# A change to a kernel

A Trainium2 kernel in raw Bass. Each change is traced through the code before it is run; then its result is given, and at the end why.

## The inputs

From the reference program:

~~~python
D_MODEL = 1024
BATCH = 1
SEQ = 256
DEPTH = 2
DEC_BATCH = 8
DEC_SEQ = 4
PAST_LEN = 2048
PAGE_SIZE = 128
N_META = 16
POOL_WINDOWS = (2, 4, 8, 16)
N_POOL_GROUPS = len(POOL_WINDOWS)
POOL_GROUP = D_MODEL // N_POOL_GROUPS
POOL_CTX = max(POOL_WINDOWS) - 1
CONV_WIDTH = 31
CONV_CTX = CONV_WIDTH - 1
D_FF = ((8 * D_MODEL // 3 + 255) // 256) * 256
N_EXPERTS = 8
TOP_K = 2
N_POOL_LAYERS = (DEPTH + 1) // 2
N_CONV_LAYERS = DEPTH // 2
DEEPNORM_ALPHA = float((2 * DEPTH) ** 0.25)
DEEPNORM_BETA = float((8 * DEPTH) ** -0.25)
LN_EPS = 1e-5
kernel_name = "hybrid_pool_conformer_deepnorm_moe_step"
_drawn_inputs = setup_inputs
def setup_inputs(seed: int = 0) -> dict:
    key = jax.random.key(seed)
    ks = jax.random.split(key, 32)
    n = lambda k, shape, s: jax.random.normal(k, shape, jnp.float32) * s
    D, F, E = D_MODEL, D_FF, N_EXPERTS
    NP, NC = N_POOL_LAYERS, N_CONV_LAYERS
    return {
        "x_prompt": n(ks[0], (BATCH, SEQ, D), 1.0),
        "x_sample": n(ks[1], (DEC_BATCH, DEC_SEQ, D), 1.0),
        "state_pool": n(ks[2], (NP, DEC_BATCH, POOL_CTX, D), 1.0),
        "state_conv": n(ks[3], (NC, DEC_BATCH, CONV_CTX, D), 0.5),
        "meta": n(ks[4], (N_META, D), 1.0),
        "pool_w": n(ks[5], (NP, N_POOL_GROUPS, POOL_GROUP, POOL_GROUP), DEEPNORM_BETA * POOL_GROUP ** -0.5),
        "pool_scale": 1.0 + n(ks[6], (NP, D), 0.1),
        "conv_w1": n(ks[7], (NC, D, 2 * D), D ** -0.5),
        "conv_b1": n(ks[8], (NC, 2 * D), 0.02),
        "conv_dw": n(ks[9], (NC, CONV_WIDTH, D), CONV_WIDTH ** -0.5),
        "conv_dw_b": n(ks[10], (NC, D), 0.02),
        "conv_ln_g": 1.0 + n(ks[11], (NC, D), 0.05),
        "conv_ln_b": n(ks[12], (NC, D), 0.02),
        "conv_w2": n(ks[13], (NC, D, D), DEEPNORM_BETA * D ** -0.5),
        "conv_b2": n(ks[14], (NC, D), 0.02),
        "ln_mix_g": 1.0 + n(ks[15], (DEPTH, D), 0.05),
        "ln_mix_b": n(ks[16], (DEPTH, D), 0.02),
        "ln_ffn_g": 1.0 + n(ks[17], (DEPTH, D), 0.05),
        "ln_ffn_b": n(ks[18], (DEPTH, D), 0.02),
        "ffn_w_gate": n(ks[19], (NP, D, F), D ** -0.5),
        "ffn_w_up": n(ks[20], (NP, D, F), D ** -0.5),
        "ffn_w_down": n(ks[21], (NP, F, D), DEEPNORM_BETA * F ** -0.5),
        "moe_router": n(ks[22], (NC, D, E), D ** -0.5),
        "moe_w_gate": n(ks[23], (NC, E, D, F), D ** -0.5),
        "moe_w_up": n(ks[24], (NC, E, D, F), D ** -0.5),
        "moe_w_down": n(ks[25], (NC, E, F, D), DEEPNORM_BETA * F ** -0.5),
    }
def setup_inputs(seed=0):
    import zlib
    import numpy as np
    out = dict(_drawn_inputs(seed))
    spreads = {}
    factors = {'conv_b1': 2.691,
     'conv_dw_b': 3.008,
     'conv_ln_g': 2.682,
     'conv_ln_b': 10.099,
     'conv_b2': 4.054}
    for name, (base, spread) in spreads.items():
        noise = np.random.default_rng([zlib.crc32(name.encode()), seed]).standard_normal(out[name].shape)
        drawn = base * np.exp(spread * noise) if base else spread * noise
        out[name] = __import__('jax').numpy.asarray(drawn.astype(out[name].dtype))
    for name, factor in factors.items():
        out[name] = (out[name] * factor).astype(out[name].dtype)
    return out
~~~

## The kernel

This version passes the check below. Parts that the changes do not touch are left out, as marked.

~~~python
from contextlib import ExitStack
import concourse.bass as bass
from concourse import mybir
F32 = mybir.dt.float32
F32R = mybir.dt.float32r
I32 = mybir.dt.int32
U32 = mybir.dt.uint32
ALU = mybir.AluOpType
ACT = mybir.ActivationFunctionType
AX = mybir.AxisListType
P = 128
RAW = 11
# ... lines 13 to 16 left out
def build_trunk(nc, x_prompt, x_sample, state_pool, state_conv, meta, pool_w, pool_scale, conv_w1,
# ... lines 18 to 21 left out
    D = x_prompt.shape[2]
    KC = D // P
    SEQ = x_prompt.shape[1]
    SB, ST_ = x_sample.shape[:2]
# ... lines 26 to 29 left out
    F = ffn_w_gate.shape[2]
    E = moe_router.shape[2]
    NPR = META + SEQ
    NS = SB * ST_
    NT = NPR + NS
    NM = SEQ + NS
    ALPHA = float(4) ** 0.25
    HALF = D // 2
    TW = 256
    TR = 2
    NJ = F // TW
    FC = F // P
    IN_ROWS = (P, P, NT - 2 * P)
    OUT_ROWS = (P, P, NM - 2 * P)
# ... lines 44 to 50 left out
    NB = NJ // 2 + 1
    BW = 2 * TW
# ... lines 53 to 65 left out
    with ExitStack() as ctx:
# ... lines 67 to 73 left out
        def const(name, shape, dt=F32):
            n = 4
            for s in shape[1:]:
                n *= s
            t = at(name, shape, dt, place[0])
            place[0] += (n + 31) // 32 * 32
            return t
# ... lines 81 to 83 left out
        ident = const("ident", [P, P])
        mean_mat = const("mean_mat", [P, P])
        ones = const("ones", [P, P])
        before = const("before", [P, P])
        slot_no = const("slot_no", [P, P])
        vec = const("vec", [P, 104 + KC * TAPS])
        eps = const("eps", [P, 1])
        router = const("router", [P, KC, E])
        logits = const("logits", [P, 3, E])
        top_v = const("top_v", [P, 3, 8])
        top_i = const("top_i", [P, 3, 8], U32)
        top_f = const("top_f", [P, 3, 2])
        prob = const("prob", [P, 3, 4])
# ... lines 97 to 106 stand in the diff
        std3 = const("std3", [P, 5])
        work = place[0]
        end = 229368
        def area(name, shape, dt, offset):
            n = 4
            for s in shape[1:]:
                n *= s
            assert work + offset + n <= end, (name, work + offset + n - end)
            return at(name, shape, dt, work + offset)
        XB = KC * NT * 4
        zT = area("zT", [P, KC, NT], F32, 0)
        x_hi = area("x_hi", [P, KC, NT], F32R, XB)
        x_lo = area("x_lo", [P, KC, NT], F32R, 2 * XB)
        A3 = 3 * XB
        PEXT = PCTX + NPR + SB * (PCTX + ST_)
        pext = area("pext", [P, KC, PEXT], F32, A3)
        dT = area("dT", [P, KC, NT], F32, A3 + KC * PEXT * 4)
# ... lines 124 to 140 left out
        uext = area("uext", [P, KC, UEXT], F32, A3)
        A4 = A3 + KC * UEXT * 4
        cacc = area("cacc", [P, KC, NM], F32, A4)
        unat = area("unat", [32, 2, D], F32, XB)
# ... lines 145 to 147 left out
        uc_hi = area("uc_hi", [P, NPE, UW], F32R, A4 + KC * NM * 4)
        uc_lo = area("uc_lo", [P, NPE, UW], F32R, A4 + KC * NM * 4 + NPE * UW * 4)
        sconv = at("sconv", [P, 2, D], F32, slot(4))
        prod = at("prod", [P, KC * SB * CCTX], F32, slot(4))
        st_t = at("st_t", [P, KC, CCTX * SB], F32, slot(5))
        cs = at("cs", [P, KC, NS], F32, slot(10))
        dw_lo = at("dw_lo", [P, TAPS, NPE], F32, slot(10) + 1024)
        dw_hi = at("dw_hi", [P, TAPS, NPE], F32R, slot(10) + 1536)
        diag_at = [(slot(8), slot(9)), (slot(6), slot(7)), (slot(4), slot(5))]
        diag_h = [at(f"diag_h{i}", [P, 2048], F32R, hi_at) for i, (hi_at, lo_at) in enumerate(diag_at)]
# ... lines 158 to 164 stand in the diff
        g_row = area("g_row", [P, D], F32, M0 + 4096)
        b_row = area("b_row", [P, D], F32, M0 + 8192)
        y_rows = area("y_rows", [P, D], F32, M0 + 12288)
# ... lines 168 to 173 stand in the diff
        ht_lo = area("ht_lo", [P, 2 * TR, P], F32R, M1 + 14336)
        yy = area("yy", [P, D], F32, 0)
        xg_rows = area("xg_rows", [P, D], F32, 4096)
        row_in = area("row_in", [P, E], U32, 8192)
        row_out = area("row_out", [P, E], U32, 8224)
        row_ys = area("row_ys", [P, 1], U32, 8256)
        row_f = area("row_f", [P, E], F32, 8288)
# ... lines 181 to 187 stand in the diff
        def sem(name):
            return ctx.enter_context(nc.semaphore(name))
        raw_landed = [sem(f"raw_landed{i}") for i in range(RAW)]
# ... lines 191 to 202 left out
        consts_ready = sem("consts_ready")
# ... lines 204 to 209 left out
        pool_step = sem("pool_step")
# ... lines 211 to 218 left out
        var_done = sem("var_done")
# ... lines 220 to 249 left out
        placed = sem("placed")
# ... lines 251 to 253 left out
        sel_ready = sem("sel_ready")
# ... lines 255 to 258 left out
        sums_loaded = sem("sums_loaded")
        rows_found = sem("rows_found")
        in_ready = sem("in_ready")
# ... lines 262 to 268 left out
        rows_ready = sem("rows_ready")
        last_stats = sem("last_stats")
# ... lines 271 to 276 stand in the diff
        xg_lo_done = sem("xg_lo_done")
        h_turned = sem("h_turned")
# ... lines 279 to 322 left out
        A_IN = 5
        A_CONV = A_IN + len(CONV_JOBS)
# ... lines 325 to 331 stand in the diff
        U_BANKS = (6, 7, 0, 1)
        Z_BEFORE = (0, KC, 2 * KC, 2 * KC)
# ... lines 334 to 346 left out
        def _(sp):
# ... lines 348 to 351 left out
            def load_vectors():
                rows = [(pool_scale[0:1], 1), (conv_b1[0:1], 2), (conv_dw_b[0:1], 1), (conv_ln_g[0:1], 1),
# ... lines 354 to 364 left out
            sp.dma_start(xin[META:P, 0, :], x_prompt[0, 0:P - META, :]).then_inc(x_landed[0], 16)
            sp.dma_start(xin[:, 1, :], x_prompt[0, P - META:2 * P - META, :]).then_inc(x_landed[1], 16)
            sp.dma_start(xin[META:META + NS, 2, :], x_sample.rearrange("b t d -> (b t) d")).then_inc(x_landed[2], 16)
# ... lines 368 to 384 left out
            def expert_tile(e, j):
                b = max(k for k in range(NB) if FIRST[k] <= j)
                at_tile = j - FIRST[b]
                if at_tile < 2 * halves(b):
                    w = (moe_w_gate, moe_w_up)[at_tile // halves(b)]
                    if b == NB - 1:
                        r0, rows, view = 0, D, wide
                    else:
                        r0, rows, view = at_tile % 2 * HALF, HALF, quad
                    cols = slice(b * BW, min((b + 1) * BW, F))
# ... lines 395 to 403 left out
            sp.dma_start(new_pool_prompt[0, 0], x_prompt[0, SEQ - PCTX:SEQ, :]).then_inc(stored, 16)
# ... lines 405 to 417 left out
            def load_sums():
                for i in range(3):
                    n = OUT_ROWS[i]
                    sp.dma_start(acc[0:n, i, :], sums_dram[P * i:P * i + n, :]).then_inc(sums_loaded, 16)
            def store_y(k):
                for i in range(3):
# ... lines 424 to 426 left out
                    else:
                        sp.dma_start(y_sample.rearrange("b t d -> (b t) d"), acc[0:NS, i, :]).then_inc(y_stored, 16)
# ... lines 429 to 478 left out
        def _(pool):
            pool.memset(ident[:], 0.0).then_inc(pool_step, 1)
            pool.wait_ge(pool_step, 1)
            pool.affine_select(out=ident[:], in_=ident[:], compare_op=ALU.not_equal, fill=1.0, base=0,
                               pattern=[[-1, P]], channel_multiplier=1).then_inc(consts_ready, 1)
            pool.memset(mean_mat[:], 1.0 / D).then_inc(consts_ready, 1)
            pool.memset(pext[:, :, 0:PCTX], 0.0).then_inc(ctx_zeroed, 1)
            pool.memset(eps[:], LN_EPS).then_inc(consts_ready, 1)
            pool.iota(slot_no[:], pattern=[[1, P]], base=0, channel_multiplier=0,
                      allow_small_or_imprecise_dtypes=True).then_inc(consts_ready, 1)
            pool.memset(ones[:], 1.0).then_inc(consts_ready, 1)
            pool.memset(before[:], 1.0).then_inc(pool_step, 1)
            pool.wait_ge(pool_step, 2)
            pool.affine_select(out=before[:], in_=before[:], compare_op=ALU.is_ge, fill=0.0, base=-1,
# ... lines 493 to 506 stand in the diff
            rows = bass.IndirectOffsetOnAxis
            def fetch(n, e):
                pool.indirect_dma_start(xg_rows[:], None, rows_dram, rows(row_in[:, e:e + 1], 0)).then_inc(xg_landed, 16)
            def add(n, e):
# ... lines 511 to 520 stand in the diff
                if e == 2:
                    pool.wait_ge(sums_stored, 64)
                    pool.wait_ge(out_ready, 1)
                elif e > 2:
                    pool.wait_ge(added, 16 * (e - 2))
                if e > 1:
                    add(e - 2, e - 2)
            pool.wait_ge(added, 16 * (E - 2))
            add(E - 2, E - 2)
            pool.wait_ge(added, 16 * (E - 1))
            pool.wait_ge(rows_stored, 48)
            pool.indirect_dma_start(z_rows[:], None, sums_dram, rows(row_out[:, E - 1:E], 0)).then_inc(z_landed, 16)
# ... lines 533 to 536 left out
            pool.indirect_dma_start(y_prompt[0], rows(row_out[:, E - 1:E], 0), y_rows[:], None,
                                    bounds_check=SEQ - 1, oob_is_err=False).then_inc(y_placed, 16)
            pool.indirect_dma_start(y_sample.rearrange("b t d -> (b t) d"), rows(row_ys[:], 0), y_rows[:], None,
                                    bounds_check=NS - 1, oob_is_err=False).then_inc(y_placed, 16)
# ... lines 541 to 547 stand in the diff
                        fetch(r * E + e, e)
                        if e:
                            pool.wait_ge(added, r * (16 * E) + 16 * (e - 1))
                            add(r * E + (e - 1), e - 1)
# ... lines 552 to 558 stand in the diff
            act.dma_start(xin[0:META, 2, :], x_prompt[0, 2 * P - META:SEQ, :]).then_inc(x_landed[2], 16)
            act.dma_start(spool[0:SB * PCTX, :], state_pool[0].rearrange("b j d -> (b j) d")).then_inc(spool_landed, 16)
            def hi(t, n=None):
# ... lines 562 to 571 left out
            for job, (i, half) in enumerate(IN_JOBS):
# ... lines 573 to 601 left out
            def norm(L, following, tile=None):
# ... lines 603 to 609 left out
                act.wait_ge(var_done, L + 1)
# ... lines 611 to 639 left out
            def diagonals(j, first, end):
                q, k0, k1 = DIAGS[j]
                n = k1 - k0
                for m in range(first, min(end, 2 * n)):
                    k, cols = k0 + m % n, slice(m % n * P, (m % n + 1) * P)
# ... lines 645 to 731 left out
            for k, (i, half) in enumerate(X_JOBS):
                n = OUT_ROWS[i]
                act.wait_ge(turned, T_XJ + k + 1)
                cols = slice(half * HALF, (half + 1) * HALF)
                act.copy(xn[0:n, i, cols], ps[(3 + k) % 8][0:n, :]).then_inc(rows_copied, 1)
            act.wait_ge(gap_ready, 1)
            act.activation(prob[:, :, 1:2], prob[:, :, 0:1], ACT.Exp).then_inc(exp_done, 1)
# ... lines 739 to 753 left out
            def one_expert(r, first, side, last):
# ... lines 755 to 757 left out
                kept = last and isinstance(r, int)
# ... lines 759 to 762 left out
                def silu(j):
                    w = halves(j) * TW
                    act.wait_ge(tile_used, t0 + (T_MOE + gate_end(j) + 1))
                    act.wait_ge(h_done, n * NB + (FC + j))
                    act.activation(sgn[:, 0:w], ps[(j + 1) % 2][:, 0:w], ACT.Silu).then_inc(silu_done, 1)
                def turn_evac(j):
                    k = halves(j) * TR
                    act.wait_ge(h_turned, n * NB + (j + 1))
# ... lines 771 to 803 left out
                for k in range(2):
                    act.activation(yy[:, k * HALF:(k + 1) * HALF], ps[6 + k][:, :], ACT.Copy,
                                   scale=share[:, bass.ds(first + side, 1)]).then_inc(yy_done, 1)
# ... lines 807 to 831 left out
        def _(pe):
            pe.wait_ge(consts_ready, N_CONSTS)
# ... lines 834 to 847 left out
            def keep_busy(count, bank=7):
                for _ in range(count):
                    pe.matmul(ps[bank][:, 0:P], mean_mat[:], mean_mat[:], start=True, stop=True)
# ... lines 851 to 885 left out
            def norm(L):
# ... lines 887 to 904 left out
                last.then_inc(var_done, 1)
                keep_busy(KEEP_BUSY, 3 if L == 0 else 7)
            def feature_block(banks, n, t, blocks, x_base=None):
                wh, wl = wide(w_hi[t % HIGH]), wide(w_lo[raw_slot(t)])
                for c in range(KC):
                    if x_base is not None:
                        pe.wait_ge(xlo_done, x_base + c + 1)
                    for bank, s in zip(banks, blocks):
                        cols = slice(s * P, (s + 1) * P)
# ... lines 914 to 933 left out
            for i in range(NJ):
# ... lines 935 to 938 left out
                for s in range(TR):
                    for c in range(KC):
                        cols = slice(c * P, (c + 1) * P)
# ... lines 942 to 968 left out
            for j, (q, k0, k1) in enumerate(DIAGS):
# ... lines 970 to 983 left out
                for k in range(k0, k1):
                    cols = slice((k - k0) * P, (k - k0 + 1) * P)
# ... lines 986 to 1007 left out
            for k, (i, half) in enumerate(X_JOBS):
# ... lines 1009 to 1015 left out
                n = OUT_ROWS[i]
# ... lines 1017 to 1021 left out
            keep_busy(4, bank=1)
            pe.wait_ge(mask_ready, 1)
            for i in range(3):
                for k in range(i + 1):
                    n = OUT_ROWS[k]
                    last = pe.matmul(ps[1][:, i * E:(i + 1) * E], (before if k == i else ones)[0:n, :], taken[0:n, k, :],
                              start=(k == 0), stop=(k == i))
            last.then_inc(placed, 1)
            for k in range(3):
                n = OUT_ROWS[k]
                last = pe.matmul(ps[2][:, 0:E], ones[0:n, :], taken[0:n, k, :], start=(k == 0), stop=(k == 2))
# ... lines 1033 to 1043 stand in the diff
                pe.wait_ge(xg_landed, 16 * g + 16)
                for half in range(2):
                    for c in range(4):
# ... lines 1047 to 1049 left out
            def one_expert(r, first, side, last):
# ... lines 1051 to 1053 left out
                def rows_block(bank, j, g):
# ... lines 1055 to 1068 left out
                def turn_h(j):
                    pe.wait_ge(h_done, n * NB + (FC + j + 1))
                    if j >= 2:
                        pe.wait_ge(ht_lo_done, n * NB + (j - 1))
# ... lines 1073 to 1075 left out
                def down(j, g):
                    pe.wait_ge(ht_lo_done, n * NB + (j + 1))
                    for i in range(halves(j)):
# ... lines 1079 to 1084 left out
                        for s, half in steps:
                            cols = slice(half * HALF, (half + 1) * HALF)
# ... lines 1087 to 1093 left out
                for j in range(NB):
# ... lines 1095 to 1098 left out
                    pe.wait_ge(silu_done, n * NB + (FC + max(0, j - 1)))
# ... lines 1100 to 1102 left out
                    pe.wait_ge(h_done, n * NB + (FC + max(0, j - 1)))
# ... lines 1104 to 1108 left out
                turn_h(NB - 1)
                if not last:
                    gather_turn(n + 1)
                down(NB - 1, TE - 1)
            def one_pass(r):
# ... lines 1114 to 1117 left out
                else:
                    with pe.Fori(0, E // 2 - 1) as d:
                        for side in range(2):
# ... lines 1121 to 1130 stand in the diff
            with pe.If(largest > P):
                with pe.Fori(1, 3) as r:
                    for k in range(len(FINDS)):
# ... lines 1134 to 1137 left out
        def _(dve):
# ... lines 1139 to 1143 left out
            def lo(t, n=None):
                dve.wait_ge(hi_ready, t + 1 if n is None else n * TE + (t + 1))
                dve.tensor_tensor(w_lo[raw_slot(t)][:], raw[raw_slot(t)][:], w_hi[t % HIGH][:],
                                  ALU.subtract).then_inc(split_ready, 1)
            for job, (i, half) in enumerate(IN_JOBS):
# ... lines 1149 to 1152 left out
                elif half == 0 and i == 2:
                    dve.wait_ge(turned, job + 1)
                    dve.tensor_copy(pext[:, 0:4, PCTX + 2 * P:PCTX + NPR], src[:, :, 0:META])
                    for c in range(4):
                        last = dve.tensor_copy(pext_s[:, c, :, PCTX:PCTX + ST_],
                                               src[:, c, META:META + NS].rearrange("p (b j) -> p b j", b=SB))
# ... lines 1159 to 1164 stand in the diff
                    dve.wait_ge(pooled, c + 1)
                    dve.scalar_tensor_tensor(out=zT[:, c, :], in0=ps[c][:, 0:NT], scalar=v(V_SCALE + c),
                                             in1=zT[:, c, :], op0=ALU.mult, op1=ALU.add).then_inc(z_done, 1)
            dve.wait_ge(evac_v, 3)
            dve.wait_ge(ctx_zeroed, 1)
            for g, w in enumerate(WINDOWS):
# ... lines 1171 to 1201 left out
            def norm(L):
# ... lines 1203 to 1210 left out
                for c in range(KC):
                    dve.tensor_tensor(z(c), z(c), ps[0][:, 0:n], ALU.subtract).then_inc(xc_done, 1)
# ... lines 1213 to 1226 left out
                for c in range(KC):
                    dve.scalar_tensor_tensor(out=z(c), in0=z(c), scalar=v(g + c), in1=rs[:, 0:n],
                                             op0=ALU.mult, op1=ALU.mult).then_inc(yg_done, 1)
# ... lines 1230 to 1235 left out
            dve.scalar_tensor_tensor(out=vec[:, V_B2:V_B2 + KC], in0=vec[:, V_FB:V_FB + KC], scalar=ALPHA,
                                     in1=vec[:, V_B2:V_B2 + KC], op0=ALU.mult, op1=ALU.add).then_inc(gains_ready, 1)
            norm(0)
            def state_products(t):
                m = CCTX - t
                first = st_t[:, 0, t * SB:t * SB + 1]
                rows = bass.AP(tensor=first.tensor, offset=first.offset,
# ... lines 1243 to 1251 left out
            for i in range(NJ):
                lo(2 * i + 2)
                lo(2 * i + 3)
                if i == 0:
                    dve.wait_ge(turned, T_CONVJ)
                    link(dve.tensor_copy(dw_hi[:], dw_cols[:, :, Q0:KC]))
                    dve.tensor_tensor(dw_lo[:], dw_cols[:, :, Q0:KC], dw_hi[:], ALU.subtract).then_inc(dw_lo_ready, 1)
# ... lines 1259 to 1271 left out
                for s in range(2):
                    q = 2 * i + s
                    dve.wait_ge(silu_done, q + 1)
                    dve.tensor_tensor(h[:, q, :], sg[s][:], ps[2 * (q % 4) + 1][:, 0:NT], ALU.mult).then_inc(h_done, 1)
            for i in range(-1, NJ):
                if 0 <= i < NJ - 1:
                    lo(T_DOWN + i + 2)
                if i + 1 < NJ:
# ... lines 1280 to 1283 left out
                    dve.tensor_tensor(h_lo[k][:], h[:, 2 * i + 2:2 * i + 4, :], h_hi[k][:],
                                      ALU.subtract).then_inc(jlo_done, 1)
            for c in range(KC):
# ... lines 1287 to 1291 left out
                dve.tensor_tensor(zT[:, c, :], zT[:, c, :], ps[c][:, 0:NT], ALU.add).then_inc(z_done, 1)
# ... lines 1293 to 1314 left out
            def sample_tap(c, d):
# ... lines 1316 to 1322 left out
                dve.scalar_tensor_tensor(out=out, in0=uext_s[:, c, :, 0:ST_ - d], scalar=v(V_DW + KC * k + c),
                                         in1=held, op0=ALU.mult, op1=ALU.add).then_inc(conv_step, 1)
                convolved.append(KC + c)
            def uc_low(c):
                dve.wait_ge(uc_hi_done, c + 1)
                dve.tensor_tensor(uc_lo[:, c, :], uext[:, Q0 + c, META:META + UW], uc_hi[:, c, :],
                                  ALU.subtract).then_inc(uc_lo_done, 1)
            for i in range(NW1 // 2):
# ... lines 1331 to 1340 left out
                for s in range(2):
# ... lines 1342 to 1346 left out
                    dve.scalar_tensor_tensor(out=uext_s[:, q, :, :],
                                             in0=src[:, NPR:NT].rearrange("p (b j) -> p b j", b=SB), scalar=v(V_B1 + q),
                                             in1=sg[s][:, NPR:NT].rearrange("p (b j) -> p b j", b=SB),
                                             op0=ALU.add, op1=ALU.mult).then_inc(u_done, 1)
# ... lines 1351 to 1367 left out
            dve.tensor_tensor(cacc[:, SHARED, 0:SEQ], cacc[:, SHARED, 0:SEQ], ps[2 + SHARED - Q0][:, 0:SEQ],
                              ALU.add).then_inc(rows_convolved, 1)
# ... lines 1370 to 1373 left out
            for i in range(NW2):
                lo(T_W2 + 2 + i)
                dve.wait_ge(tile_used, T_W2 + i + 1)
                for s in range(2):
                    q = 2 * i + s
                    dve.wait_ge(scaled, KC + q + 1)
                    dve.tensor_tensor(zT[:, q, META:NT], zT[:, q, META:NT], ps[q][:, 0:NM], ALU.add).then_inc(z_done, 1)
# ... lines 1381 to 1395 left out
            dve.tensor_tensor(prob[:, :, 0:1], top_v[:, :, 1:2], top_v[:, :, 0:1], ALU.subtract).then_inc(gap_ready, 1)
            link(dve.tensor_copy(top_f[:], top_i[:, :, 0:2]))
            for i in range(3):
                for k, pick in enumerate((pick1, pick2)):
                    last = dve.tensor_scalar(pick[:, i, :], slot_no[:, 0:E], top_f[:, i, k:k + 1], None, ALU.is_equal)
            link(last)
            for i in range(3):
                n = OUT_ROWS[i]
                last = dve.tensor_tensor(taken[0:n, i, :], pick1[0:n, i, :], pick2[0:n, i, :], ALU.add)
            last.then_inc(mask_ready, 1)
            dve.wait_ge(exp_done, 1)
# ... lines 1407 to 1424 stand in the diff
                shape = [P, e1 - e0, 3, P]
                dve.tensor_tensor(sel[:, e0:e1, :, :], slot_no[:].unsqueeze(1).unsqueeze(1).to_broadcast(shape),
                                  slot_of[:, :, e0:e1].rearrange("p i e -> p e i").unsqueeze(3).to_broadcast(shape),
# ... lines 1428 to 1457 stand in the diff
                dve.tensor_copy(row_out[:], row_f[:]).then_inc(out_ready, 1)
            output_rows(0)
            def rows_stats(k, i):
                n = OUT_ROWS[i]
                for half in range(2):
                    dve.bn_stats(stats[0:n, i, half, :],
                                 acc[0:n, i, half * HALF:(half + 1) * HALF]).then_inc(fin_half, 1)
                dve.wait_ge(fin_half, 6 * k + 2 * i + 2)
                dve.bn_aggr(mv[0:n, i, :], stats[0:n, i, :, :].rearrange("p a b -> p (a b)")).then_inc(fin_stats, 1)
            def rows_center(k, i):
                n = OUT_ROWS[i]
                dve.wait_ge(fin_stats, 3 * k + i + 1)
                dve.scalar_tensor_tensor(out=acc[0:n, i, :], in0=acc[0:n, i, :], scalar=mv[0:n, i, 0:1],
                                         in1=g_row[0:n, :], op0=ALU.subtract, op1=ALU.mult).then_inc(fin_g, 1)
            def rows_scale(k, i):
                n = OUT_ROWS[i]
                dve.wait_ge(fin_std, 3 * k + i + 1)
                dve.reciprocal(std3[0:n, i:i + 1], std3[0:n, i:i + 1]).then_inc(fin_recip, 1)
                dve.wait_ge(fin_g, 3 * k + i + 1)
                dve.wait_ge(fin_recip, 3 * k + i + 1)
                dve.scalar_tensor_tensor(out=acc[0:n, i, :], in0=acc[0:n, i, :], scalar=std3[0:n, i:i + 1],
                                         in1=b_row[0:n, :], op0=ALU.mult, op1=ALU.add).then_inc(fin_out, 1)
            def xg_low(g):
                for k in range(2):
                    dve.wait_ge(xg_hi_done, 2 * g + (k + 1))
                    dve.tensor_tensor(xg_lo[:, 4 * k:4 * k + 4, :],
                                      ps[1 + 2 * k][:, :].rearrange("p (c n) -> p c n", c=4),
                                      xg_hi[:, 4 * k:4 * k + 4, :], ALU.subtract).then_inc(xg_lo_done, 1)
            def one_expert(r, first, side, last):
# ... lines 1487 to 1489 left out
                kept = last and isinstance(r, int)
# ... lines 1491 to 1493 left out
                def mult(j):
                    w = halves(j) * TW
                    dve.wait_ge(silu_done, n * NB + (FC + j + 1))
                    dve.wait_ge(tile_used, n * TE + (T_MOE + up_end(j) + 1))
                    dve.tensor_tensor(hn[:, 0:w], sgn[:, 0:w], ps[2 + (j + 1) % 2][:, 0:w], ALU.mult).then_inc(h_done, 1)
                def turn_low(j):
                    k = halves(j) * TR
                    dve.wait_ge(ht_hi_done, n * NB + (j + 1))
                    dve.tensor_tensor(ht_lo[:, 0:k, :], ps[4 + j % 2][:, 0:k * P].rearrange("p (c n) -> p c n", c=k),
                                      ht_hi[:, 0:k, :], ALU.subtract).then_inc(ht_lo_done, 1)
                for j in range(NB):
                    a = FIRST[j] + AHEAD
# ... lines 1506 to 1511 stand in the diff
                        ahead(a + 2)
# ... lines 1513 to 1521 stand in the diff
                        ahead(a + 5)
# ... lines 1523 to 1539 stand in the diff
                ahead(TE + AHEAD - 1)
            def last_rows():
                dve.wait_ge(z_landed, 16)
                for k in range(2):
                    cols = slice(k * HALF, (k + 1) * HALF)
# ... lines 1545 to 1548 left out
                    dve.scalar_tensor_tensor(out=yy[:, cols], in0=ps[6 + k][:, :], scalar=share[:, E - 1:E],
                                             in1=z_rows[:, cols], op0=ALU.mult, op1=ALU.add).then_inc(yy_done, 1)
                    dve.wait_ge(yy_done, 2 * E - 1 + k)
                    dve.bn_stats(stats[:, 3, k, :], yy[:, cols]).then_inc(last_step, 1)
# ... lines 1553 to 1555 left out
                dve.scalar_tensor_tensor(out=y_rows[:], in0=yy[:], scalar=mv[:, 3, 0:1], in1=g_row[:],
                                         op0=ALU.subtract, op1=ALU.mult).then_inc(last_step, 1)
# ... lines 1558 to 1560 left out
                dve.scalar_tensor_tensor(out=y_rows[:], in0=y_rows[:], scalar=std3[:, 3:4], in1=b_row[:],
                                         op0=ALU.mult, op1=ALU.add).then_inc(rows_ready, 1)
            def sample_rows():
                link(dve.tensor_scalar(small[:, 0:1], row_f[:, E - 1:E], float(SEQ), None, ALU.is_lt))
                link(dve.tensor_scalar(small[:, 0:1], small[:, 0:1], 65536.0, float(SEQ), ALU.mult, ALU.subtract))
                link(dve.tensor_tensor(row_ys[:], row_f[:, E - 1:E], small[:, 0:1], ALU.add))
            def one_pass(r):
# ... lines 1568 to 1574 left out
                else:
                    with dve.Fori(0, E // 2 - 1) as d:
                        for side in range(2):
                            one_expert(r, 2 * d, side, False)
# ... lines 1579 to 1584 stand in the diff
            largest = dve.value_load(most_i[0:1, 0:1], min_val=0, max_val=NM)
            with dve.If(largest > P):
                dve.wait_ge(y_placed, 32)
                with dve.Fori(1, 3) as r:
                    dve.wait_ge(gathered, r * (2 * E))
                    dve.wait_ge(added, r * (16 * E))
                    dve.tensor_scalar(slot_of[:, :, 0:E], slot_of[:, :, 0:E], float(P), None,
                                      ALU.subtract).then_inc(slots_moved, 1)
# ... lines 1593 to 1601 stand in the diff
                    xg_low(r * E)
                    one_pass(r)
                dve.wait_ge(sums_loaded, 96)
                for i in range(3):
                    rows_stats(1, i)
                for i in range(3):
                    rows_center(1, i)
                for i in range(3):
                    rows_scale(1, i)
_INS = ['x_prompt', 'x_sample', 'state_pool', 'state_conv', 'meta', 'pool_w', 'pool_scale', 'conv_w1', 'conv_b1',
# ... lines 1612 to 1632 left out
~~~

## The check

Each version is built for the chip and then run in the instruction-level simulator with its race detector on. The run must end, and the outputs must be finite and agree with the reference within bounds. A version can fail by a data race, a semaphore race, a deadlock, NaN or inf, wrong values, a read of memory that it has not written, or a refusal by the build. The simulator fills memory that was never written with NaN and refuses most reads of bytes that still belong to an earlier tile.

## Change 1, to the kernel above

~~~diff
--- before.py
+++ after.py
@@ -97,10 +97,11 @@
         pick1 = const("pick1", [P, 3, E])
         pick2 = const("pick2", [P, 3, E])
         taken = const("taken", [P, 3, E])
-        GC = E + 2
-        gate = const("gate", [P, 3, GC])
+        GC = 2 * E + 2
+        row_cols = const("row_cols", [P, 3, GC], F32R)
+        any_row = const("any_row", [P, 1], U32)
         slot_of = const("slot_of", [P, 3, E + 1])
-        trash = const("trash", [P, 2])
+        trash = const("trash", [P, 5])
         most = const("most", [P, 1])
         most_i = const("most_i", [P, 1], I32)
         mv = const("mv", [P, 4, 2])
@@ -158,7 +159,7 @@
         diag_l = [at(f"diag_l{i}", [P, 2048], F32R, lo_at) for i, (hi_at, lo_at) in enumerate(diag_at)]
         M0 = XB
         xn = area("xn", [P, 3, D], F32, M0)
-        sel = area("sel", [P, E, 3, P], F32, M0 + 12288)
+        sel = area("sel", [P, E, 3, P], F32R, M0 + 12288)
         acc = area("acc", [P, 3, D], F32, M0 + 24576)
         logits_t = area("logits_t", [E, NM], F32, M0 + 24576)
         z_rows = area("z_rows", [P, D], F32, M0)
@@ -168,6 +169,7 @@
         M1 = M0 + 36864
         xg_hi = area("xg_hi", [P, KC, P], F32R, M1)
         xg_lo = area("xg_lo", [P, KC, P], F32R, M1 + 4096)
+        hn_all = area("hn_all", [P, D], F32, M1 + 8192)
         hn = area("hn", [P, BW], F32, M1 + 8192)
         sgn = area("sgn", [P, BW], F32, M1 + 10240)
         ht_hi = area("ht_hi", [P, 2 * TR, P], F32R, M1 + 12288)
@@ -181,7 +183,9 @@
         share = area("share", [P, E], F32, 8320)
         small = area("small", [P, 8], F32, 8352)
         stats = area("stats", [P, 4, 2, 6], F32, 8384)
-        found = area("found", [P, 1 + E * (GC + 1)], F32, 8576)
+        gate = area("gate", [P, 3, E], F32, 9280)
+        found = area("found", [P, 1 + E + E * (GC + 1)], F32, 8576)
+        assert 8576 + 4 * (1 + E + E * (GC + 1)) <= 9280
         rows_dram = nc.dram_tensor("rows_dram", (NM, D), F32, kind="Internal").ap()
         sums_dram = nc.dram_tensor("sums_dram", (NM + P, D), F32, kind="Internal").ap()
         ps = [ctx.enter_context(nc.psum_tensor(f"bank{i}", [P, 512], F32)) for i in range(8)]
@@ -271,6 +275,9 @@
         last_std = sem("last_std")
         first_half = sem("first_half")
         rows_moved = sem("rows_moved")
+        warmed = sem("warmed")
+        first_found = sem("first_found")
+        gate_step = sem("gate_step")
         found_moved = sem("found_moved")
         last_step = sem("last_step")
         xg_hi_done = sem("xg_hi_done")
@@ -325,7 +332,7 @@
         A_U = A_CONV + len(U_JOBS)
         AHEAD = 5
         EARLY_TILES = 3
-        FINDS = ((0, 1, 4), (1, 4, 5), (4, E, 6))
+        FINDS = ((0, E // 2, 5), (E // 2, E, 6))
         MEAN_LAG = 2
         KEEP_BUSY = 12
         MEAN_AHEAD = 4
@@ -493,14 +500,15 @@
                                pattern=[[1, P]], channel_multiplier=-1).then_inc(consts_ready, 1)
             for t in (logits, taken, slot_of):
                 pool.memset(t[:], 0.0 if t is not slot_of else NEG).then_inc(consts_ready, 1)
-            pool.memset(gate[:], 0.0).then_inc(pool_step, 1)
+            pool.iota(any_row[:], pattern=[[1, 1]], base=0, channel_multiplier=1).then_inc(consts_ready, 1)
+            pool.memset(row_cols[:].bitcast(F32), 0.0).then_inc(pool_step, 1)
             pool.iota(trash[:, 0:1], pattern=[[1, 1]], base=NM, channel_multiplier=1,
                       allow_small_or_imprecise_dtypes=True).then_inc(consts_ready, 1)
             pool.iota(trash[:, 1:2], pattern=[[1, 1]], base=-NM, channel_multiplier=-1,
                       allow_small_or_imprecise_dtypes=True).then_inc(consts_ready, 1)
             pool.wait_ge(pool_step, 3)
-            pool.memset(gate[:, :, 0:1], 1.0).then_inc(consts_ready, 1)
-            pool.iota(gate[:, :, GC - 1:GC], pattern=[[P, 3], [1, 1]], base=0, channel_multiplier=1,
+            pool.memset(row_cols[:, :, 0:1].bitcast(F32), 1.0).then_inc(consts_ready, 1)
+            pool.iota(trash[:, 2:5], pattern=[[P, 3]], base=0, channel_multiplier=1,
                       allow_small_or_imprecise_dtypes=True).then_inc(consts_ready, 1)
             pool.wait_ge(var_done, 2)
             pool.memset(uext[:, :, 0:CCTX], 0.0).then_inc(ctx_zeroed, 1)
@@ -511,10 +519,12 @@
                 pool.wait_ge(yy_done, 2 * n + 2)
                 pool.indirect_dma_start(sums_dram, rows(row_out[:, e:e + 1], 0), yy[:], None,
                                         compute_op=ALU.add).then_inc(added, 16)
+            pool.wait_ge(var_done, 4)
+            pool.indirect_dma_start(hn_all[:], None, x_prompt[0], rows(any_row[:], 0)).then_inc(warmed, 16)
             pool.wait_ge(rows_stored, 48)
             pool.wait_ge(in_ready, 1)
             fetch(0, 0)
-            pool.wait_ge(in_ready, 3)
+            pool.wait_ge(in_ready, 2)
             for e in range(1, E):
                 pool.wait_ge(gathered, 2 * e)
                 fetch(e, e)
@@ -541,7 +551,7 @@
             with pool.If(largest > P):
                 pool.indirect_dma_start(sums_dram, rows(row_out[:, E - 1:E], 0), yy[:], None).then_inc(added, 16)
                 for r in (1, 2):
-                    pool.wait_ge(in_ready, r * 3 + 3)
+                    pool.wait_ge(in_ready, r * 2 + 2)
                     pool.wait_ge(out_ready, r + 1)
                     for e in range(E):
                         pool.wait_ge(gathered, r * (2 * E) + 2 * e)
@@ -552,7 +562,7 @@
                     pool.wait_ge(added, r * (16 * E) + 16 * (E - 1))
                     add(r * E + (E - 1), E - 1)
                     pool.wait_ge(added, r * (16 * E) + 16 * E)
-        N_CONSTS = 13
+        N_CONSTS = 14
         @block.scalar
         def _(act):
             act.dma_start(xin[0:META, 0, :], meta).then_inc(x_landed[0], 16)
@@ -1033,11 +1043,11 @@
             last.then_inc(counted, 1)
             def find_rows(r, k):
                 e0, e1, bank = FINDS[k]
-                pe.wait_ge(sel_ready, r * len(FINDS) + (k + 1))
+                pe.wait_ge(sel_ready, r * len(FINDS) + (k + 2))
                 for e in range(e0, e1):
                     for i in range(3):
                         n = OUT_ROWS[i]
-                        last = pe.matmul(ps[bank][:, GC * e:GC * (e + 1)], sel[0:n, e, i, :], gate[0:n, i, :],
+                        last = pe.matmul(ps[bank][:, GC * e:GC * (e + 1)], sel[0:n, e, i, :], row_cols[0:n, i, :],
                                          start=(i == 0), stop=(i == 2))
                 last.then_inc(rows_found, 1)
             def gather_turn(g):
@@ -1121,10 +1131,16 @@
                             one_expert(r, 2 * d, side, False)
                     for side in range(2):
                         one_expert(r, E - 2, side, side == 1)
+            pe.wait_ge(sel_ready, 1)
+            for i in range(3):
+                n = OUT_ROWS[i]
+                last = pe.matmul(ps[1][:, 0:2], sel[0:n, 0, i, :], row_cols[0:n, i, GC - 2:GC],
+                                 start=(i == 0), stop=(i == 2))
+            last.then_inc(first_found, 1)
             for k in range(len(FINDS)):
                 pe.wait_ge(acc_ready, FINDS[k][2] - 2)
                 find_rows(0, k)
-            keep_busy(8, bank=1)
+            keep_busy(4, bank=7)
             one_pass(0)
             pe.wait_ge(flag_ready, 1)
             largest = pe.value_load(most_i[0:1, 0:1], min_val=0, max_val=NM)
@@ -1159,6 +1175,7 @@
                     last.then_inc(evac_v, 1)
             dve.wait_ge(consts_ready, N_CONSTS)
             link(dve.tensor_scalar(recip[:], slot_no[:, 0:16], 1.0, None, ALU.add))
+            dve.tensor_copy(row_cols[:, :, GC - 1], trash[:, 2:5])
             link(dve.reciprocal(recip[:], recip[:]))
             def residual(chunks):
                 for c in chunks:
@@ -1407,18 +1424,13 @@
             link(dve.tensor_scalar(prob[:, :, 2:3], prob[:, :, 1:2], 1.0, None, ALU.add))
             link(dve.reciprocal(prob[:, :, 2:3], prob[:, :, 2:3]))
             link(dve.tensor_tensor(prob[:, :, 3:4], prob[:, :, 1:2], prob[:, :, 2:3], ALU.mult))
-            dve.wait_ge(placed, 1)
             for i in range(3):
                 last = dve.tensor_scalar(pick1[:, i, :], pick1[:, i, :], prob[:, i, 2:3], None, ALU.mult)
             link(last)
+            dve.wait_ge(placed, 1)
             for i in range(3):
                 last = dve.scalar_tensor_tensor(out=slot_of[:, i, 0:E], in0=ps[1][:, i * E:(i + 1) * E], scalar=1.0,
                                                 in1=taken[:, i, :], op0=ALU.add, op1=ALU.mult)
-            for i in range(3):
-                n = OUT_ROWS[i]
-                last = dve.scalar_tensor_tensor(out=gate[0:n, i, 1:1 + E], in0=pick2[0:n, i, :],
-                                                scalar=prob[0:n, i, 3:4], in1=pick1[0:n, i, :],
-                                                op0=ALU.mult, op1=ALU.add)
             link(last)
             link(dve.tensor_scalar(slot_of[:, :, 0:E], slot_of[:, :, 0:E], 1.0, None, ALU.subtract))
             def select(e0, e1):
@@ -1428,30 +1440,39 @@
                                   ALU.is_equal).then_inc(sel_ready, 1)
             found_at = found[:, 0:GC * E].rearrange("p (e c) -> p e c", c=GC)
             found_row = found_at[:, :, GC - 1]
-            def input_rows(k):
-                e0, e1, bank = FINDS[k]
-                cols = slice(GC * e0, GC * e1)
-                dve.tensor_copy(row_in[:, e0:e1], ps[bank][:, cols].rearrange("p (e c) -> p e c", c=GC)[:, :, GC - 1])\
-                    .then_inc(in_ready, 1)
-                dve.tensor_copy(found[:, cols], ps[bank][:, cols]).then_inc(found_moved, 1)
+            def found_share(c):
+                return found[:, c:c + E * (GC + 1)].rearrange("p (e c) -> p e c", c=GC + 1)[:, :, 0]
             select(0, 1)
-            select(1, 4)
             dve.wait_ge(turned, T_XJ + len(X_JOBS))
-            dve.wait_ge(rows_found, 1)
-            input_rows(0)
-            select(4, E)
+            for i in range(3):
+                n = OUT_ROWS[i]
+                last = dve.scalar_tensor_tensor(out=gate[0:n, i, :], in0=pick2[0:n, i, :], scalar=prob[0:n, i, 3:4],
+                                                in1=pick1[0:n, i, :], op0=ALU.mult, op1=ALU.add)
+            last.then_inc(gate_step, 1)
+            dve.wait_ge(first_found, 1)
+            dve.tensor_copy(row_in[:, 0:1], ps[1][:, 1:2]).then_inc(in_ready, 1)
+            dve.wait_ge(gate_step, 1)
+            dve.tensor_copy(row_cols[:, :, 1:1 + E], gate[:]).then_inc(gate_step, 1)
+            dve.wait_ge(gate_step, 2)
+            dve.tensor_tensor(row_cols[:, :, 1 + E:1 + 2 * E], gate[:], row_cols[:, :, 1:1 + E],
+                              ALU.subtract).then_inc(gate_step, 1)
+            dve.wait_ge(gate_step, 3)
+            select(1, E // 2)
+            select(E // 2, E)
             dve.wait_ge(counted, 1)
             link(dve.tensor_reduce(most[:], ps[2][:, 0:E], AX.X, ALU.max))
             dve.tensor_copy(most_i[:], most[:]).then_inc(flag_ready, 1)
-            for k in (1, 2):
-                dve.wait_ge(rows_found, k + 1)
-                input_rows(k)
+            dve.wait_ge(rows_found, 1)
+            dve.tensor_copy(found[:, 0:GC * (E // 2)], ps[5][:, 0:GC * (E // 2)]).then_inc(found_moved, 1)
+            dve.wait_ge(rows_found, 2)
+            dve.tensor_copy(found[:, GC * (E // 2):GC * E], ps[6][:, GC * (E // 2):GC * E]).then_inc(found_moved, 1)
+            dve.wait_ge(found_moved, 2)
+            dve.tensor_copy(row_in[:, 1:E], found_row[:, 1:E]).then_inc(in_ready, 1)
             def output_rows(r):
                 dve.wait_ge(found_moved, r * len(FINDS) + len(FINDS))
                 dve.tensor_scalar(row_f[:], found_at[:, :, 0], trash[:, 1:2], trash[:, 0:1], ALU.mult,
                                   ALU.add).then_inc(rows_moved, 1)
-                dve.tensor_copy(share[:], found[:, 1:].rearrange("p (e c) -> p e c", c=GC + 1)[:, :, 0])\
-                    .then_inc(rows_moved, 1)
+                dve.tensor_tensor(share[:], found_share(1), found_share(1 + E), ALU.add).then_inc(rows_moved, 1)
                 dve.wait_ge(rows_moved, r * 3 + 2)
                 dve.tensor_tensor(row_f[:], row_f[:], found_row, ALU.add).then_inc(rows_moved, 1)
                 dve.wait_ge(rows_moved, r * 3 + 3)
@@ -1506,6 +1527,9 @@
                     ahead(a)
                     if halves(j) == 2:
                         ahead(a + 1)
+                    if kept and j == NB - 2:
+                        dve.wait_ge(sums_loaded, 48)
+                        rows_stats(0, 0)
                     if j:
                         turn_low(j - 1)
                     if halves(j) == 2:
@@ -1513,9 +1537,10 @@
                         ahead(a + 3)
                     else:
                         ahead(a + 1)
+                    if kept and j == NB - 2:
+                        rows_stats(0, 1)
                     if kept and j == NB - 1:
-                        for i in range(2):
-                            rows_center(0, i)
+                        rows_center(0, 2)
                     mult(j)
                     if 0 < j < NB - 1:
                         ahead(a + 4)
@@ -1523,17 +1548,14 @@
                     elif j:
                         ahead(a + 2)
                     if kept and j == NB - 2:
-                        dve.wait_ge(sums_loaded, 48)
-                        for i in range(3):
-                            rows_stats(0, i)
+                        rows_stats(0, 2)
                         dve.wait_ge(rows_landed, 32)
+                        for i in range(2):
+                            rows_center(0, i)
                 if kept:
-                    rows_center(0, 2)
-                    for i in range(2):
+                    for i in range(3):
                         rows_scale(0, i)
                 turn_low(NB - 1)
-                if kept:
-                    rows_scale(0, 2)
                 if not last:
                     xg_low(n + 1)
                 ahead(TE + AHEAD - 2)
@@ -1579,6 +1601,7 @@
                     for side in range(2):
                         one_expert(r, E - 2, side, side == 1)
             xg_low(0)
+            dve.wait_ge(warmed, 16)
             one_pass(0)
             last_rows()
             dve.wait_ge(flag_ready, 1)
@@ -1593,9 +1616,11 @@
                     dve.wait_ge(slots_moved, r)
                     for e0, e1, bank in FINDS:
                         select(e0, e1)
-                    for k in range(len(FINDS)):
+                    for k, (e0, e1, bank) in enumerate(FINDS):
                         dve.wait_ge(rows_found, r * len(FINDS) + (k + 1))
-                        input_rows(k)
+                        dve.tensor_copy(found[:, GC * e0:GC * e1], ps[bank][:, GC * e0:GC * e1]).then_inc(found_moved, 1)
+                    dve.wait_ge(found_moved, r * len(FINDS) + len(FINDS))
+                    dve.tensor_copy(row_in[:], found_row).then_inc(in_ready, 2)
                     output_rows(r)
                     for j in range(EARLY_TILES):
                         lo(T_MOE + j, r * E)
~~~

### Trace

1. Hunks in order.
- Constants: `GC` goes from 10 to 18 (E=8). `row_cols` is F32R [P,3,18], `any_row` is new, `trash` has 5 columns, and `gate` leaves the constants.
- `sel` becomes F32R. `hn_all` is laid over `hn` and `sgn`. `gate` moves into the zT range, and `found` grows there.
- Semaphores `warmed`, `first_found` and `gate_step` are added. `FINDS` shrinks to banks 5 and 6.
- Pool: iotas, a bitcast memset, a warming gather after `var_done` 4, and in_ready thresholds 1, 2 and `r * 2 + 2`. `N_CONSTS` is 14.
- PE: the sel_ready threshold is `k + 2`, a matmul goes to ps[1][:,0:2], and `keep_busy(4, bank=7)` replaces `keep_busy(8, bank=1)`.
- DVE: row-number copy, gate split, new found/row_in copies, share as a sum, moved statistics, `dve.wait_ge(warmed, 16)`, and the If path.

2. Sizes. NT=304 and XB=9728. `found` takes 1+8+152=161 floats, 644 bytes, so 8576..9220. `gate` is 96 bytes, 9280..9376, below 9728. Its first write follows `dve.wait_ge(turned, T_XJ + len(X_JOBS))`, the end of the zT transposes. The full `gate[:]` read at i=2 covers partitions 32..127 that the loop did not write. Those bytes are zT chunk 7, columns 208..215, already written. The matmuls read only `[0:n]`, so they do not matter.

3. Constants count. One increment (`any_row`) is added. The row_cols memset of column 0 replaces the gate one, and the trash iota replaces the gate iota. 13+1=14 holds. The full memset raises pool_step to 3, and `pool.wait_ge(pool_step, 3)` orders the column-0 write. DVE writes column 17 after all constants. Its copy has no increment, but the later DVE `sel_ready` increment comes from a strict FIFO engine.

4. First find. PE waits for sel_ready 1, then reads row_cols columns 16:18. Does the DVE write of columns 9..16 overlap that read? `dve.wait_ge(first_found, 1)` stands before both gate copies, so column 16 is still the memset zero. Writing ps[1] follows the `slot_of` read of ps[1], because select(0,1) depends on it. Column 1 of the result is the row number.

5. Numbers. Row ids are at most 383, and sel is 0 or 1. The gate is split into a rounded part (columns 1..8) and a remainder (9..16). For expert e, `found_share(1)` picks 1+19e, which is column 1+e of block e. `found_share(9)` picks 9+19e, column 9+e. The last index is 142, plus the slice end inside 161 floats. Sums restore the gate. Columns 144..160 are only slice padding.

6. sel_ready. Selects are (0,1), (1,4), (4,8), giving 1, 2, 3. find_rows(0,0) waits for 2 and find_rows(0,1) for 3. In the If path, r=1 adds 2 and gives 4 and 5, and the waits are 2+2=4 and 2+3=5. For r=2 they are 6 and 7, matching. in_ready: 1 and 2 at r=0, then +2 each, so 4 and 6 against `r * 2 + 2`. found_moved: 2 per pass, against `r * len(FINDS) + len(FINDS)`. All agree.

7. Warming gather. `hn_all` spans M1+8192..M1+12288, exactly hn and sgn. uc_lo also reaches into it, but it feeds the conv half that norm 3 follows. Other areas there are in left-out lines. Who waits before reuse? Only DVE waits on `warmed`, so `hn` is guarded. `sgn` is first written by ACT: `act.activation(sgn[:, 0:w], ps[(j + 1) % 2]...)`, behind `tile_used` for the gate tiles and `h_done` at FC+0. That h_done value was reached in the dense FFN.

8. Can PE finish gate block 0 before DVE passes `warmed`? `xg_low(0)` precedes the wait, and three early tiles appear to be split beforehand, of which the gate half needs tiles 0 and 1. So tile_used may not carry the warmed edge. ACT's `hi` calls before silu(0) are left out and may wait for later tiles, so this race is likely but not closed on paper.

9. Bank 7. `X_JOBS` evacuations use `ps[(3 + k) % 8]`: k=2 is bank 5, k=3 is bank 6, k=4 is bank 7, k=5 is bank 0. PE takes banks back through `pe.wait_ge(acc_ready, FINDS[k][2] - 2)`: bank 5 needs 3 and bank 6 needs 4. The same rule gives 5 for bank 7. After find_rows(0,1) PE holds acc_ready at 4 only, and then `keep_busy(4, bank=7)` writes ps[7][:,0:128].

10. Does another edge cover job 4? sel_ready 3 comes from DVE, which waited for `exp_done`. That orders ACT's xn copies, which stand before the Exp. The acc evacuations signalled by acc_ready are in left-out lines, but the `bank - 2` formula only makes sense if each count releases a PSUM bank after a second read. DVE's printed waits (first_found, gate_step, turned, placed) carry no acc_ready. Nothing printed orders the acc read of bank 7 before the PE write. The PSUM page calls same-bank access by two engines a collision, and the overwrite would also corrupt acc. The old bank 1 had its last DVE read ahead of the fillers before the selects, so it needed no such wait.

11. Moved statistics. `rows_stats(0,0)` has its `sums_loaded` 48 wait ahead of it, and tiles 1 and 2 follow in order. fin_half stays in order 0,1,2. Centers 0,1 follow `rows_landed`. Center 2 is in j=NB-1, and scales 0..2 follow it. fin_g counts 1..3 match.

12. Weighing. The counts, sizes and arithmetic hold. The bank 7 filler matmuls against the acc evacuation of job 4, met first, lack an ordering edge, and ACT's sgn write against the warming DMA may lack one. Some left-out lines could still supply an edge, which keeps a pass possible. The forecast is a data race.

Verdict before the run: it fails with a data race (chance of passing: 35 in 100).

### Result

The version read memory that it had not written, or went out of bounds.

~~~text
RuntimeError: Attempt to read data for sbuf tensor gate_162 (id: 119) accessed memory that's potentially conflicting with
  - zT_101 (line 73, 
~~~

## Trying a fix

The message names a read of `gate_162` (id 119) that reaches bytes still held by `zT_101`; line 73 belongs to zT, and the text is cut there. `gate` lies at offset 9280, inside zT's 9728 bytes. The new loop writes `gate[0:n, i, :]`, and for i=2 `OUT_ROWS` gives n = 288 - 256 = 32. Partitions 32..127 of that block, bytes 9344..9376, keep zT as owner. The new `dve.tensor_copy(row_cols[:, :, 1:1 + E], gate[:])` reads them, as does the `tensor_tensor` after it. Step 2 saw this gap but called it harmless. Every partition must be written before either read. Widening the loop cures both: `pick1`, `pick2` and `prob` are already computed on all partitions, and the finds still read only `[0:n]`.

~~~diff
--- before.py
+++ after.py
@@ -1446,7 +1446,6 @@
             dve.wait_ge(turned, T_XJ + len(X_JOBS))
             for i in range(3):
-                n = OUT_ROWS[i]
-                last = dve.scalar_tensor_tensor(out=gate[0:n, i, :], in0=pick2[0:n, i, :], scalar=prob[0:n, i, 3:4],
-                                                in1=pick1[0:n, i, :], op0=ALU.mult, op1=ALU.add)
+                last = dve.scalar_tensor_tensor(out=gate[:, i, :], in0=pick2[:, i, :], scalar=prob[:, i, 3:4],
+                                                in1=pick1[:, i, :], op0=ALU.mult, op1=ALU.add)
             last.then_inc(gate_step, 1)
             dve.wait_ge(first_found, 1)
~~~

All 96 bytes of `gate` are now written on 128 partitions before both whole-tile reads, so no byte there stays with zT. The wider write stands behind the same `turned` wait, and no count or area changes. The padding rows are finite, since `logits` is zeroed beforehand. Faults that the stop may have hidden are the bank 7 filler of steps 9 and 10 and the `sgn` write of step 8; both rest on left-out lines. A pass is somewhat more likely than not. Chance of passing: 62 in 100.

The patched version failed with a data race.

~~~text
PsumBankConflict: PSUM bank conflict (core 0): PE WRITE(bank7) and the earlier Activation READ(bank7) both use PSUM bank 7, partitions 0-31, and nothing orders them: the earlier instruction is Activation instruction #474 and engine PE is only synchronized with Activation instructions through #473. Two engines may not access one 2048-byte PSUM bank within the same 32-partition quadrant at the same time, reads included and whether or not their bytes overlap (here partitions 0-31 on Activation and 0-127 on PE): the bank is one single-ported RAM per partition and the hardware does not arbitrate. On trn2 the NEFF runs to completion and NRT reports TRAINIUM_NC_ERROR_TYPE_PSUM_COLLISION (NRT_EXEC_COMPLETED_WITH_ERR, code 1004), a colliding read can return corrupted data and a colliding Activation or DVE write is mostly dropped; measured for every pairing of a PE write, an Activation read or write and a DVE read or write in one block, clean across quadrants and across banks. Order the two with a semaphore wait, or put them on different banks. (neuron-cc's scheduler fences such pairs, in a pa
~~~

### A second try, on top of the first

The read of `gate` is gone; a second fault that it hid now shows, the one of steps 9 and 10. PE's write of bank 7 meets Activation's read #474 there, with PE synchronized only through #473. `FINDS` now ends at bank 6, so PE has waited for `acc_ready` 4, while X job 4 sits in bank (3 + 4) % 8 = 7. By the rule `bank - 2`, bank 7 needs `acc_ready` 5; that #474 raises it is likely, being in left-out lines. The new line `keep_busy(4, bank=7)` set this off, and wants that wait in front. Step 8 names another edge that may be missing: `sgn` lies under `hn_all`, yet only DVE waits for `warmed`. One wait on Activation, before its first `sgn` write, supplies it.

~~~diff
--- before.py
+++ after.py
@@ -747,4 +747,5 @@
             act.wait_ge(gap_ready, 1)
             act.activation(prob[:, :, 1:2], prob[:, :, 0:1], ACT.Exp).then_inc(exp_done, 1)
+            act.wait_ge(warmed, 16)
             preload(ACT.Silu)
             for k, (i, half) in enumerate(X_JOBS):
@@ -1141,4 +1142,5 @@
                 pe.wait_ge(acc_ready, FINDS[k][2] - 2)
                 find_rows(0, k)
+            pe.wait_ge(acc_ready, 5)
             keep_busy(4, bank=7)
             one_pass(0)
~~~

Count 5 puts the fillers after Activation's last read of bank 7, and the gather finishes before any later Activation write. Neither wait should close a cycle: Pool issues the gather after `var_done` 4, which the trace places before this phase, and the evacuations likely need nothing from PE after its finds. The risk is that `acc_ready` counts otherwise in the left-out lines, or that a later bank or area conflict was hidden. A pass is likelier than not. Chance of passing: 73 in 100.

The patched version passed the check.

The last run confirms that `acc_ready` 5 orders the fillers behind the evacuation, which the try read from left-out lines; it was not run on a chip. The patch cures the bank 7 fault and keeps the change. The wait for `warmed` is a guess no run tested alone; after the Exp it holds back all later Activation work, where one before the `sgn` write would hold less. "last read of bank 7" is false: `ps[6 + k]` is read later. "The read of `gate` is gone" is false too: both `gate[:]` reads are still there, and only their fault is gone. "Every partition must be written" is too strong: narrower reads would also do.

## Why change 1 failed

The stated check decides the first fault: most reads may not take in bytes that still belong to an earlier buffer. Before the change a full memset covered `gate`, in storage of its own. By the code that read alone would not harm a chip's result. For the second, the Trainium skill's PSUM page lets no two engines use one bank in the same quadrant at once. The old fillers used bank 1.

The trace in hindsight. Step 2 met the first fault and dismissed it. It placed the unwritten part of `gate[:]` rightly, then assumed that "already written" and unused results excuse the read. `area("gate", [P, 3, E], F32, 9280)`, `gate[0:n, i, :]` with n=32 and `gate[:]` together showed the failure before any run.

Steps 9 and 10 hold. They named the missing edge at `keep_busy(4, bank=7)`, and the run of the first try reported it.

Step 8 called a race on `sgn` with the warming DMA likely. No run reported it. The first two runs stopped on other faults, and the patched version carries a wait against it.

Step 12 forecast a data race and said that the bank 7 access would be "met first". The failure came, but of another kind. The reads of `gate[:]` stand before `select(1, E // 2)`, whose `sel_ready` count `find_rows(0, 0)` waits for, so they come before `keep_busy(4, bank=7)`.

To carry over. When a buffer is laid over an earlier buffer's bytes, compare the partitions and columns written under the new name with every read. Most full `[:]` reads fail this check when the writes, such as `[0:n]`, leave some of their partitions out, even if the extra rows are never used. When filler matmuls move to another PSUM bank, find the other engines' reads and writes of that bank on both sides of the fillers. Each that shares a 32-partition quadrant with the fillers must be ordered against them, by a wait of its own or through a chain of waits that already exists.
